# A change to a kernel

A Trainium2 kernel in raw Bass. Each change is traced through the code before it is run; then its result is given, and at the end why.

## The inputs

From the reference program:

~~~python
D_MODEL = 1024
BATCH = 1
SEQ = 128
DEPTH = 2
DEC_BATCH = 1
DEC_SEQ = 512
PAST_LEN = 128
GRID_W = 64
N_MIXERS = 2
N_MLA_LAYERS = (DEPTH + 1) // 2
N_NAT_LAYERS = DEPTH // 2
MLA_HEADS = 16
MLA_NOPE_DIM = 64
MLA_ROPE_DIM = 32
MLA_V_DIM = 64
MLA_Q_LORA = 384
MLA_KV_LORA = 256
MLA_IN_DIM = MLA_Q_LORA + MLA_KV_LORA + MLA_ROPE_DIM
MLA_SCALE = (MLA_NOPE_DIM + MLA_ROPE_DIM) ** -0.5
ROPE_THETA = 10000.0
NAT_HEADS = 16
NAT_HEAD_DIM = D_MODEL // NAT_HEADS
NAT_SCALE = NAT_HEAD_DIM ** -0.5
WIN_H = 8
WIN_W = 16
Q_COLS = WIN_W
K_COLS = 2 * WIN_W
N_COL_BLOCKS = GRID_W // Q_COLS
N_EXPERTS = 16
N_GROUPS = 4
EXPERTS_PER_GROUP = N_EXPERTS // N_GROUPS
TOPK_GROUPS = 1
TOP_K = 2
D_EXPERT = 256
Q_BLOCK = 128
NORM_EPS = 1e-6
NEG_INF = -1e30
kernel_name = 'hybrid_mla_natten_grouped_moe_diffusion_step'
~~~

The reference program's inputs, by name, type and shape:

~~~text
x_prompt: float32 [1, 128, 1024]
x_sample: float32 [1, 512, 1024]
cache_mla_ckv: float32 [1, 1, 128, 256]
cache_mla_krope: float32 [1, 1, 128, 32]
cache_nat_k: float32 [1, 1, 128, 16, 64]
cache_nat_v: float32 [1, 1, 128, 16, 64]
c: float32 [1, 1024]
c_ctx: float32 [1024]
w_ada: float32 [2, 1024, 6144]
b_ada: float32 [2, 6144]
norm_mix: float32 [2, 1024]
norm_ffn: float32 [2, 1024]
norm_final: float32 [1024]
mla_w_in: float32 [1, 1024, 672]
mla_q_norm: float32 [1, 384]
mla_w_uq: float32 [1, 384, 1536]
mla_kv_norm: float32 [1, 256]
mla_w_ukv: float32 [1, 256, 2048]
mla_w_o: float32 [1, 1024, 1024]
nat_w_qkv: float32 [1, 1024, 3072]
nat_rpb: float32 [1, 16, 15, 31]
nat_w_o: float32 [1, 1024, 1024]
w_router: float32 [1024, 16]
router_bias: float32 [16]
moe_w_gate: float32 [2, 16, 1024, 256]
moe_w_up: float32 [2, 16, 1024, 256]
moe_w_down: float32 [2, 16, 256, 1024]
~~~

## The kernel

This version passes the check below. Parts that the changes do not touch are left out, as marked.

~~~python
from contextlib import ExitStack
import numpy as np
import concourse.bass as bass
from concourse import mybir
F32 = mybir.dt.float32
I32 = mybir.dt.int32
U32 = mybir.dt.uint32
ALU = mybir.AluOpType
ACT = mybir.ActivationFunctionType
AXX = mybir.AxisListType.X
P = 128
D = 1024
KD = D // P
NT = 5
CTX = 4
TOK = NT * P
DEPTH = 2
# ... lines 18 to 25 left out
E, G4, DE = 16, 4, 256
# ... lines 27 to 35 left out
MAXT = E + XTILES
TILES = MAXT + 2
STAT = E - 1
NH = 768
MZ = 1340
C_ID, C_TRI, C_ONE = 0, 128, 256
C_MASK = 384
C_SPARE = 257
C_COS, C_SIN = 896, 960
C_TOK = 1024
# ... lines 46 to 52 left out
NCONST = 1083
K_IOTA, K_LT, K_STEP, K_BASE, K_FIRST = 0, 128, 384, 388, 404
# ... lines 55 to 89 left out
def build(nc, a, o):
    with ExitStack() as ctx:
        def sem(name):
            return ctx.enter_context(nc.semaphore(name))
        def sb(name, n, parts=P, dt=F32):
            return ctx.enter_context(nc.sbuf_tensor(name, [parts, n], dt))
        const = sb("const", NCONST)
        X = sb("resid", NT * D)
        W = sb("weights", 3 * 4096)
        HT = sb("ht", KD * TOK)
        R = sb("rows", 6 * D)
        BIG = sb("big", 20480)
# ... lines 102 to 108 left out
        rt = sb("route", 1340 + 96)
        rti = sb("slot_of", 6 * NT, P, U32)
        rtx = sb("tiles", 32, 1, I32)
# ... lines 112 to 116 left out
        ones = const[:, C_ONE:C_ONE + 1].to_broadcast([P, P])
        tri = const[:, C_TRI:C_TRI + P]
# ... lines 119 to 126 left out
        def big(off, n, k=None):
            assert off + n <= 20480
            v = BIG[:, off:off + n]
            return v if k is None else v.rearrange("p (k n) -> p k n", k=k)
        def bank(b, n=512, at=0):
            return PS[:, b * 512 + at:b * 512 + at + n]
        hT = HT[:, :].rearrange("p (k t) -> p k t", k=KD)
        OT = hT
        HB = [big(7296 + i * D, D) for i in range(NT)]
# ... lines 136 to 160 left out
        gat = HB[0:2]
        gatT = big(11776, D, KD)
# ... lines 163 to 166 left out
        grow = big(512, D)
        last_tok = big(1536, 13)
# ... lines 169 to 174 stand in the diff
        paid = big(10896, 4 * NT * TILES).rearrange("p (q x n) -> p q x n", x=2, n=TILES)
        vecs = big(7000, P)
# ... lines 177 to 180 left out
        rpbr = rpbs[:, ::-1, :]
        zero = big(3400, D)
# ... lines 183 to 189 stand in the diff
        modD = nc.dram_tensor("modrows", [DEPTH, 2, 6 * D], F32).ap()
        toepD = nc.dram_tensor("toeplitz", [H, 2 * ROWS, TLEN], F32).ap()
        hD, xD = ([nc.dram_tensor(f"{n}rows{l}", [TOK + P, D], F32).ap() for l in range(DEPTH)] for n in "hx")
        s_const, s_x, s_vec, s_par, s_ck = (sem(n) for n in ("const_in", "x_in", "vec_in", "gains_and_router_in", "mlacache_in"))
        s_yz, s_toep, s_toepd, s_rows = (sem(n) for n in (
            "scratch_zeroed", "toep_built", "toep_stored", "bias_rows_and_rpb_in"))
        s_vt, s_vc, s_cond, s_sg = (sem(n) for n in ("vec_transposed", "vec_copied", "cond_ready", "cond_sigmoid"))
        s_dve, s_pool, s_act = sem("dve_chain"), sem("pool_chain"), sem("act_chain")
        NORMS = ("m0", "f0", "m1", "f1", "fin")
        n_sd, n_rs, n_ha, n_hd, n_tr, n_ta, n_td = (sem(f"norm_{n}") for n in (
            "sqrt", "rstd", "scaled", "h_dve", "transposed", "hT_act", "hT_dve"))
        n_st = sem("norm_stored")
        STORED = ("f0", "f1", "fin")
        def stored(norm):
            return 16 * NT * (2, 4, 5)[STORED.index(norm)]
# ... lines 205 to 212 left out
        x_rdy = sem("x_ready")
        r_ab = sem("rows_in")
        r_g = sem("gates_in")
        m_mm, m_b, m_cp, m_st, m_tr, m_md = (sem(f"ada_{n}") for n in ("products", "bias_in", "rows", "stored", "transposed", "columns"))
        w_in = [sem(f"w_in{i}") for i in range(4)]
        w_used = [sem(f"w_used{i}") for i in range(3)] + [None]
        g_mm, g_ea, g_ed = (sem(f"products_{x}") for x in ("done", "taken_act", "taken_dve"))
        AT_MM = {"win": 0, "uq": 10, "wo0": 42, "vproj": 52, "wo1": 62}
        AT_EA = {"win": 0, "uq": 5, "vproj": 21}
        AT_ED = {"win": 0, "uq": 5, "wo0": 21, "vproj": 31, "wo1": 36}
        l_sd, l_rs, l_n, l_tr, l_ta, l_td, l_rope, l_qr, k_rc = (sem(n) for n in (
            "lat_sqrt", "lat_rstd", "lat_normed", "lat_transposed", "lat_T_act", "lat_T_dve",
            "k_rope_ready", "q_rope_ready", "krope_copied"))
        a_s, a_mx, a_ex, a_ri, a_pt, a_pa, a_pd, a_pv, a_oc, a_o = (sem(f"att_{n}") for n in (
            "scores", "max", "exp", "rinv", "pT", "pT_act", "pT_dve", "pv", "oT_raw", "oT"))
        k_mm, k_ea, k_ed, q_mm, q_ea = (sem(n) for n in ("kT_done", "kT_act", "kT_dve", "qT_done", "qT_act"))
# ... lines 229 to 234 left out
        b_in = [sem(f"bias_in{i}") for i in range(4)]
        b_ok = sem("bias_masked")
        qk_mm, qk_ea, qk_ed = sem("qkT_done"), sem("qkT_act"), sem("qkT_dve")
# ... lines 238 to 245 stand in the diff
        e_gw, e_dw, e_gi, e_ys = ([[sem(f"moe{l}_{n}{i}") for i in range(2)] for l in range(DEPTH)] for n in (
            "gateup_in", "down_in", "rows_in", "y_stored"))
        e_tab, e_next = ([sem(f"moe{l}_{n}") for l in range(DEPTH)] for n in ("tables_ready", "last_tiles_moved"))
        c_in = [sem(f"x_back{t}") for t in range(NT)]
        (e_tr, e_ta, e_td, e_gu, e_sg, e_ga, e_ac, e_at, e_ae, e_dn, e_gr, e_yd) = (
            [sem(f"moe{l}_{n}") for l in range(DEPTH)] for n in (
                "rowsT", "rowsT_act", "rowsT_dve", "gateup", "sigmoid", "silu", "acts", "actsT", "actsT_sbuf",
                "down", "gate_rows", "y_rows"))
        s_out = sem("outputs")
        e_gate = sem("gather_may_start")
# ... lines 256 to 290 left out
        def _(sp):
# ... lines 292 to 316 left out
            for l in range(DEPTH):
                def load_gu(n):
                    b = n % 5
                    sp.dma_start(GU[b], a["gu"][l][n]).then_inc(u_in[b], 16)
# ... lines 321 to 335 left out
                    load_gu(3)
                sp.wait_ge(w_used[2], static_done(2))
# ... lines 338 to 350 stand in the diff
                    sp.wait_ge(w_used[1], static_done(1))
                    load_gu(3)
                load_dn(3)
                sp.wait_ge(rr_lg, NT * (l + 1))
                load_gu(4)
                for n in range(5, STAT):
# ... lines 357 to 361 left out
                sp.wait_ge(rr_tab, l + 1)
# ... lines 363 to 372 left out
                sp.wait_ge(e_dn[l], trips * 2 + (STAT - 2))
# ... lines 374 to 390 left out
        def _(pool):
            chain = [0]
            def link(ins):
                chain[0] += 1
                ins.then_inc(s_pool, 1)
                pool.wait_ge(s_pool, chain[0])
# ... lines 397 to 454 left out
            def halves(v, nh):
# ... lines 456 to 471 left out
            def attention_1():
# ... lines 473 to 489 left out
                for j in range(2):
                    pool.wait_ge(g_ea, AT_EA["vproj"] + 5)
                    pool.wait_ge(g_ed, AT_ED["vproj"] + 5)
# ... lines 493 to 500 left out
            for l in range(DEPTH):
# ... lines 502 to 508 left out
                pool.dma_start(rk, a["const"][:, NCONST:]).then_inc(r_ab, 16)
                pool.wait_ge(x_rdy, hrow(s, NT))
                gates_in(s, l, 40)
                def rows_of(token, par):
                    pool.indirect_dma_start(gat[par], None, hD[l], bass.IndirectOffsetOnAxis(
# ... lines 514 to 524 stand in the diff
                                            yb[par], None, compute_op=ALU.add).then_inc(e_ys[l][par], 16)
                def last_token(n):
                    return last_tok[:, n:n + 1]
                def add_static(n):
# ... lines 529 to 531 left out
                    add_rows(tok_at[:, n:n + 1], n % 2)
                for n in range(3, STAT + 2):
                    if n == STAT:
                        pool.wait_ge(e_tab[l], 1)
                    pool.wait_ge(e_tr[l], n - 1)
# ... lines 537 to 540 left out
                if l == 1:
                    pool.wait_ge(rr_lg, NT * 2)
                    pool.dma_start(gfin, bass.AP(a["gfin"].tensor, 0, [[0, P], [1, D]])).then_inc(r_ab, 16)
                pool.wait_ge(rr_tab, l + 1)
                trips = pool.value_load(rtx[0:1, 31:32], min_val=1, max_val=5)
                with pool.Fori(0, trips) as i:
                    for j in range(2):
                        pool.wait_ge(e_tr[l], i * 2 + (STAT + 1 + j))
                        pool.nop().then_inc(e_gate, 1)
                        rows_of(last_token(3 + j), 1 - j)
                        pool.wait_ge(e_yd[l], i * 2 + (STAT + j))
                        pool.wait_ge(e_ys[l][1 - j], i * 16 + (112, 128)[j])
# ... lines 553 to 559 stand in the diff
                    pool.nop().then_inc(e_gate, 1)
                    pool.tensor_copy(last_tok[:, 0:11], moved_tok).then_inc(e_next[l], 1)
                    pool.wait_ge(e_next[l], i * 2 + 2)
                    pool.nop().then_inc(e_gate, 1)
                pool.wait_ge(e_yd[l], trips * 2 + STAT)
# ... lines 565 to 568 left out
        def _(pe):
# ... lines 570 to 593 left out
            def x_transposes(s, t):
                if s[0] == "f":
                    pe.wait_ge(n_hd, 2 * hrow(s, t + 1) - 1)
                else:
                    pe.wait_ge(n_ha, plain(s, t + 1))
                back = 1 if s[0] == "f" else 2
                if t >= back:
                    pe.wait_ge(n_ta, hcol(s, t + 1 - back))
                    pe.wait_ge(n_td, hcol(s, t + 1 - back))
                b = 0 if s[0] == "f" else 2 * (t % 2)
                for c in range(KD):
                    if s[0] == "f" and c == 4:
                        pe.wait_ge(n_hd, 2 * hrow(s, t + 1))
                    ins = transpose(bank(b, P, c * P), (HM if s == "m1" else HB)[t][:, c * P:(c + 1) * P])
                ins.then_inc(n_tr, 1)
            def logit_parts(l, t):
                s = f"f{l}"
                pe.wait_ge(n_ta, hcol(s, t + 1))
                pe.wait_ge(n_td, hcol(s, t + 1))
                if t == 0:
                    pe.wait_ge(s_par, 64)
                    pe.wait_ge(rr_m, (NT + 1) * l + 1)
                at = 3 * 512 + t % 2 * P
                for k in range(2):
                    for g in range(4):
                        n = 2 * g + k
                        ins = pe.matmul(PS[32 * g:32 * g + E, at:at + P], wrt[:, n * E:(n + 1) * E], hT[:, n, t * P:(t + 1) * P],
                                        start=(k == 0), stop=(k == 1))
                ins.then_inc(rr_lt, 1)
            def logits(l, t):
                pe.wait_ge(rr_lc, NT * l + t + 1)
# ... lines 625 to 651 stand in the diff
                    if u % 2 == 0:
                        pe.wait_ge(g_ea, AT_EA[name] + u // 2)
                    else:
                        pe.wait_ge(g_ed, AT_ED[name] + u // 2)
# ... lines 656 to 846 left out
            def out_projection(l):
                name = f"wo{l}"
# ... lines 849 to 851 left out
                for t in range(NT):
                    for j in range(2):
                        u = 2 * t + j
# ... lines 855 to 884 stand in the diff
                    pe.wait_ge(e_gi[l][par], gi)
# ... lines 886 to 899 stand in the diff
                    pe.wait_ge(e_ac[l], ready)
                    for c in range(2):
                        ins = transpose(bank(5, P, c * P), actv[:, c * P:(c + 1) * P])
                    ins.then_inc(e_at[l], 1)
                def down(b, w_in_, w_ready, tiles, free):
                    pe.wait_ge(w_in_, w_ready)
                    pe.wait_ge(e_ae[l], tiles)
                    if free is not None:
                        pe.wait_ge(e_yd[l], free)
                    w = DN[b].rearrange("p (k n) -> p k n", k=2)
                    for n in range(2):
# ... lines 911 to 920 stand in the diff
                    acts_T(n + 1)
                pe.wait_ge(rr_tab, l + 1)
                trips = pe.value_load(rtx[0:1, 31:32], min_val=1, max_val=5)
# ... lines 924 to 930 stand in the diff
                pe.wait_ge(e_dn[l], trips * 2 + STAT)
                pe.wait_ge(e_ta[l], trips * 2 + (STAT + 1))
                pe.wait_ge(e_td[l], trips * 2 + (STAT + 1))
            out_projection(0)
            moe(0)
            def v_unit(u):
                t, j = WIN[u]
                gemm_unit("vproj", u, 512, KD, lambda k: hT[:, k, t * P:(t + 1) * P], lambda k: wv[j][:, k, :])
# ... lines 939 to 941 left out
            for u, (t, j) in enumerate(WIN):
# ... lines 943 to 945 left out
                pe.wait_ge(n_td, hcol("m1", t + 1))
# ... lines 947 to 1047 left out
        def _(act):
            chain = [0]
            def link(ins):
                chain[0] += 1
                ins.then_inc(s_act, 1)
                act.wait_ge(s_act, chain[0])
            def rms(s, t):
# ... lines 1055 to 1057 left out
                act.activation(sd[:, t:t + 1], ss[:, t:t + 1], ACT.Sqrt, scale=1.0 / D, bias=const[:, C_EPS:C_EPS + 1]).then_inc(n_sd, 1)
            def scaled(s, t):
                act.wait_ge(n_rs, upto(s, t + 1))
                at = 50 + 5 * NORMS.index(s) + t
                act.activation((HM if s == "m1" else HB)[t], x_(t), ACT.Copy, scale=st[:, at:at + 1]).then_inc(n_ha, 1)
            def warm(func):
                act.activation(st[:, 140:141], const[:, C_EPS:C_EPS + 1], func)
            def f_stage(l):
                s = f"f{l}"
                def store(t):
                    act.wait_ge(n_hd, 2 * hrow(s, t + 1))
                    act.dma_start(hD[l][t * P:(t + 1) * P, :], HB[t]).then_inc(n_st, 16)
                def columns(t):
                    act.wait_ge(n_tr, upto(s, t + 1))
                    act.activation(hT[:, 0:4, t * P:(t + 1) * P], bank(0).rearrange("p (c n) -> p c n", c=4), ACT.Copy).then_inc(n_ta, 1)
                def scores(t):
                    act.wait_ge(rr_lg, NT * l + t + 1)
                    act.activation(rt[:, t * E:(t + 1) * E], bank(6, E, t * E), ACT.Sigmoid).then_inc(rr_sg, 1)
# ... lines 1076 to 1097 stand in the diff
                for t in range(NT + 2):
                    if t < NT:
                        act.wait_ge(c_in[t], 32)
                        rms("fin", t)
                    if t >= 2:
                        v = t - 2
                        act.wait_ge(n_ha, plain("fin", v + 1))
                        act.dma_start(o["y"][v * P:(v + 1) * P, :], HB[v]).then_inc(n_st, 16)
                act.wait_ge(n_st, stored("fin"))
# ... lines 1107 to 1109 left out
            act.activation(st[:, 144:160], vecT[:, 0:16], ACT.Sigmoid).then_inc(s_sg, 1)
            act.wait_ge(s_const, 16)
            for t in range(NT + 1):
# ... lines 1113 to 1115 left out
                if t >= 1:
                    v = t - 1
                    act.wait_ge(n_tr, v + 1)
                    act.activation(hT[:, 0:4, v * P:(v + 1) * P], bank(2 * (v % 2)).rearrange("p (c n) -> p c n", c=4), ACT.Copy).then_inc(n_ta, 1)
            act.wait_ge(n_ta, NT)
            act.wait_ge(n_td, NT)
# ... lines 1122 to 1195 left out
            def pT_out(l, w, dst, n):
# ... lines 1197 to 1200 left out
                act.activation(dst[:, 0:n], bank(4, n), ACT.Copy).then_inc(a_pa, 1)
            def o_out(l, w):
# ... lines 1203 to 1205 left out
                act.activation(OT[:, p, t * P:(t + 1) * P], bank(7, P, t * P if i else 0), ACT.Copy).then_inc(a_oc, 1)
# ... lines 1207 to 1209 left out
            for w in range(NW + 2):
# ... lines 1211 to 1224 left out
                if 1 <= w <= NW:
                    pT_out(0, w - 1, PTm[(w - 1) % 2], 512 if (w - 1) % NT else P)
# ... lines 1227 to 1241 stand in the diff
                act.wait_ge(rr_tab, l + 1)
                trips = act.value_load(rtx[0:1, 31:32], min_val=1, max_val=5)
                with act.Fori(0, trips) as i:
                    for j in range(2):
                        sigmoid(i * 2 + (STAT + 1 + j), i * 2 + (STAT + j))
                        rows_T(i * 2 + (STAT + 2 + j))
                warm(ACT.Sqrt)
# ... lines 1249 to 1254 left out
            def v_out(u):
                act.wait_ge(g_mm, AT_MM["vproj"] + u + 1)
                t, j = WIN[u]
                act.activation(nv[:, t, j * 512:(j + 1) * 512], bank(4), ACT.Copy).then_inc(g_ea, 1)
# ... lines 1259 to 1304 left out
        def _(dve):
            chain = [0]
            def link(ins):
                chain[0] += 1
                ins.then_inc(s_dve, 1)
                dve.wait_ge(s_dve, chain[0])
            def tt(dst, x, y, op):
                return dve.tensor_tensor(dst, x, y, op)
# ... lines 1313 to 1333 left out
            def mod_columns(i):
                l, j = divmod(i, 12)
                j = FRONT[j] if l == 0 else j
                k0 = j % 2 * 4
                dve.wait_ge(m_tr, col_rank(i) + 1)
                src = PS[:, mod_at(i):mod_at(i) + P].rearrange("p (g r) -> p r g", r=32)[:, 0:2, :]
                at = 16 + 24 * l
                dst = mod[:, j // 2, :, k0:k0 + 4]
                ins = tt(dst, src, vecT[:, at + 4 * j:at + 4 * j + 4].unsqueeze(1).to_broadcast([P, 2, 4]), ALU.add)
                if j >= 2:
                    link(ins)
                    gain = vecT[:, at + 16 + k0:at + 20 + k0].unsqueeze(1).to_broadcast([P, 2, 4])
                    ins = dve.scalar_tensor_tensor(out=dst, in0=dst, scalar=1.0, in1=gain, op0=ALU.add, op1=ALU.mult)
                ins.then_inc(m_md, 1)
# ... lines 1348 to 1479 left out
            def o_out(l, w):
# ... lines 1481 to 1484 left out
                tt(ot, ot, PS[:, RB:RB + P], ALU.mult).then_inc(a_o, 1)
            for w in range(NW + 2):
# ... lines 1487 to 1501 left out
                    pT_out(0, w - 1, PTm[(w - 1) % 2][:, 512:512 + n], PS[:, 5 * 512:5 * 512 + n])
                if w >= 2:
# ... lines 1504 to 1520 stand in the diff
            def f_stage(l):
# ... lines 1522 to 1524 left out
                def v3(at, n=80, t=NT):
                    return rt[:, at:at + n].rearrange("p (t e) -> p t e", t=t)
                sc, bi, ms, tm, pos = (v3(c) for c in (0, 80, 160, 560, 640))
                oh = [v3(320), v3(400)]
                M = v3(MZ)
                hi, lo = rs_[:, 0:8], rs_[:, 8:16]
# ... lines 1531 to 1544 stand in the diff
                    u = 2 * t + j
                    dve.wait_ge(g_mm, AT_MM[f"wo{l}"] + u + 1)
                    tt(tmpw[j], bank(4 + j), row(4 + t // CTX)[:, j * 512:(j + 1) * 512], ALU.mult).then_inc(g_ed, 1)
                    dve.wait_ge(g_ed, AT_ED[f"wo{l}"] + u + 1)
                    xs = x_(t)[:, j * 512:(j + 1) * 512]
                    ins = tt(xs, xs, tmpw[j], ALU.add)
                    if j == 1:
                        ins.then_inc(x_rdy, 1)
                def h_rows(t):
# ... lines 1554 to 1557 left out
                    for j in range(2):
# ... lines 1559 to 1561 left out
                        tt(HB[t][:, n], HB[t][:, n], row(2 + t // CTX)[:, n], ALU.add).then_inc(n_hd, 1)
                def columns(t):
                    dve.wait_ge(n_tr, upto(s, t + 1))
                    dve.tensor_copy(hT[:, 4:8, t * P:(t + 1) * P], bank(1).rearrange("p (c n) -> p c n", c=4)).then_inc(n_td, 1)
                def groups(t):
                    dve.wait_ge(rr_sg, NT * l + t + 1)
                    if t == 0:
                        dve.wait_ge(s_par, 64)
                    link(tt(bi[:, t, :], sc[:, t, :], rt[:, 1320:1336], ALU.add))
                    b = bi[:, t, :].rearrange("p (g q j) -> p g q j", q=2, j=2)
                    h4, l4 = (v.rearrange("p (g q) -> p g q", q=2) for v in (hi, lo))
                    tt(h4, b[:, :, :, 0], b[:, :, :, 1], ALU.max)
                    link(tt(l4, b[:, :, :, 0], b[:, :, :, 1], ALU.min))
                    tt(g_a, h4[:, :, 0], h4[:, :, 1], ALU.max)
                    tt(g_b, h4[:, :, 0], h4[:, :, 1], ALU.min)
                    link(tt(g_c, l4[:, :, 0], l4[:, :, 1], ALU.max))
                    link(tt(g_b, g_b, g_c, ALU.max))
                    link(tt(g_a, g_a, g_b, ALU.add))
                def first_max(dst, v, n, minus):
# ... lines 1581 to 1585 left out
                    else:
                        link(dve.tensor_scalar(dst, first[:, 0:n], km, None, ALU.is_equal))
                def choose(t):
                    first_max(gm, g_a, G4, True)
                    m = ms[:, t, :]
                    link(dve.scalar_tensor_tensor(out=m.rearrange("p (g j) -> p g j", j=4), in0=gm.unsqueeze(2).to_broadcast([P, G4, 4]), scalar=-NEG,
                                                  in1=bi[:, t, :].rearrange("p (g j) -> p g j", j=4), op0=ALU.mult, op1=ALU.add))
                    for c in range(2):
# ... lines 1594 to 1608 stand in the diff
                    h_rows(t)
# ... lines 1610 to 1618 stand in the diff
                link(reduce(sm[4], tm, ALU.add))
                link(tt(tm, oh[1], sc, ALU.mult))
# ... lines 1621 to 1645 stand in the diff
                link(dve.scalar_tensor_tensor(out=pos, in0=rank, scalar=float(P), in1=base.unsqueeze(1).to_broadcast([P, NT, E]),
                                              op0=ALU.is_ge, op1=ALU.mult))
# ... lines 1648 to 1654 stand in the diff
                link(dve.tensor_copy(rti[:, 0:n], rt[:, 960:970]))
# ... lines 1656 to 1670 stand in the diff
                link(dve.tensor_copy(tx[:, 0:E], const[0:1, C_I16:C_I16 + E]))
                link(dve.tensor_copy(tx[:, MAXT:MAXT + 5], const[0:1, C_FREE:C_FREE + 5]))
                cm = cmp_.rearrange("p (x e) -> p x e", x=XTILES)
                link(tt(cm, incl[0:1, :].unsqueeze(1).to_broadcast([1, XTILES, E]),
                        const[0:1, C_X9:C_X9 + XTILES].unsqueeze(2).to_broadcast([1, XTILES, E]), ALU.is_le))
                link(reduce(tx[:, E:MAXT], cm, ALU.add))
# ... lines 1677 to 1680 left out
                dve.tensor_copy(rtx[:, :], tx).then_inc(rr_tab, 1)
            def moe(l):
                def rows_T(ready):
                    dve.wait_ge(e_tr[l], ready)
                    dve.tensor_copy(gatT[:, 4:8, :], bank(4).rearrange("p (c n) -> p c n", c=4)).then_inc(e_td[l], 1)
                def acts(gate, ready, free):
                    dve.wait_ge(e_sg[l], ready)
                    tt(sig, sig, bank(0, DE), ALU.mult).then_inc(e_ga[l], 1)
                    dve.wait_ge(e_ga[l], ready)
                    if free is not None:
                        dve.wait_ge(e_at[l], free)
                    dve.scalar_tensor_tensor(out=actv, in0=sig, scalar=gate, in1=bank(0, DE, DE),
                                             op0=ALU.mult, op1=ALU.mult).then_inc(e_ac[l], 1)
                def acts_T(ready):
                    dve.wait_ge(e_at[l], ready)
# ... lines 1696 to 1848 left out
    ins = {n[3:]: nc.dram_tensor(n, v.shape, F32, kind="ExternalInput").ap() for n, v in arrays.items()}
# ... lines 1850 to 1857 left out
~~~

## The check

Each version is built for the chip and then run in the instruction-level simulator with its race detector on. The run must end, and the outputs must be finite and agree with the reference within bounds. A version can fail by a data race, a semaphore race, a deadlock, NaN or inf, wrong values, a read of memory that it has not written, or a refusal by the build. The simulator fills memory that was never written with NaN and refuses most reads of bytes that still belong to an earlier tile.

## Change 1, to the kernel above

~~~diff
--- before.py
+++ after.py
@@ -169,6 +169,7 @@
         moved_tok = big(1552, 11)
         last = big(1568, 26).rearrange("p (x n) -> p x n", x=2)
         moved = big(1600, 22).rearrange("p (x n) -> p x n", x=2)
+        first_tok = big(1632, 1)
         tok_at, gate_at = info[:, 0:STAT], info[:, STAT:2 * STAT]
         place = big(9344, 2 * NT * P).rearrange("p (q n) -> p q n", n=P)
         in_tile = big(10624, 2 * NT * TILES).rearrange("p (q n) -> p q n", n=TILES)
@@ -183,7 +184,8 @@
         rk = big(0, NK)
         hot = [big(at, NT * P).rearrange("p (t n) -> p t n", t=NT) for at in (512, 1152)]
         rs_ = big(1792, 128)
-        pay2 = big(1920, 4 * NT, NT)
+        pay2 = big(1920, NT)
+        upto_M = [rt[:, MZ:MZ + E]] + [big(6400 + t * E, E) for t in range(NT - 1)]
         GU = [big(2304, 4096), big(15616, 4096), W[:, 0:4096], W[:, 4096:8192], HT[:, 0:4096]]
         DN = [W[:, 8192:10240], W[:, 10240:12288], R[:, 0:2048], R[:, 2048:4096]]
         gfin = HT[:, 4096:4096 + D]
@@ -238,8 +240,8 @@
         kc_in, kc_tr, kc_ta, kc_td = sem("natcache_in"), sem("kc_ko_transposed"), sem("kcT_kout_act"), sem("kcT_kout_dve")
         ko_out = sem("kout_stored")
         vs_in = sem("v_shifted")
-        rr_lt, rr_lc, rr_lg, rr_sg, rr_m, rr_cnt, rr_tab, rr_hot, rr_info = (sem(n) for n in (
-            "logitsT_parts", "logitsT_copied", "logits", "scores", "choice", "ranks", "tile_table", "first_slots", "first_info"))
+        rr_lt, rr_lc, rr_lg, rr_sg, rr_m, rr_cnt, rr_tot, rr_tab, rr_hot, rr_info = (sem(n) for n in (
+            "logitsT_parts", "logitsT_copied", "logits", "scores", "choice", "ranks", "choices_summed", "tile_table", "first_slots", "first_info"))
         u_in = [sem(f"expert_gateup_in{i}") for i in range(5)]
         d_in = [sem(f"expert_down_in{i}") for i in range(4)]
         DNS = (4, 4, 3, 3)
@@ -338,13 +340,12 @@
                 load_dn(0)
                 if l == 0:
                     load_dn(1)
-                sp.wait_ge(e_gi[l][0], 16)
                 sp.wait_ge(e_gi[l][1], 16)
                 if l == 1:
                     load_dn(1)
                 sp.wait_ge(w_used[0], static_done(0))
                 load_gu(2)
-                sp.wait_ge(e_gi[l][0], 32)
+                sp.wait_ge(e_gi[l][0], 16)
                 sp.wait_ge(n_hd, 2 * hrow(f"f{l}", NT))
                 load_dn(2)
                 if l == 0:
@@ -514,11 +515,9 @@
                         ap=token.bitcast(U32), axis=0)).then_inc(e_gi[l][par], 16)
                 pool.wait_ge(n_st, stored(s))
                 pool.wait_ge(n_tr, upto(s, NT))
-                for k in range(2):
-                    pool.wait_ge(rr_info, 3 * l + k + 1)
-                    rows_of(tok_at[:, k:k + 1], k)
-                pool.wait_ge(rr_info, 3 * l + 3)
-                pool.wait_ge(e_tr[l], 1)
+                pool.wait_ge(rr_info, 2 * l + 1)
+                rows_of(first_tok, 1)
+                pool.wait_ge(rr_info, 2 * l + 2)
                 rows_of(tok_at[:, 2:3], 0)
                 def add_rows(token, par):
                     pool.indirect_dma_start(xD[l], bass.IndirectOffsetOnAxis(ap=token.bitcast(U32), axis=0),
@@ -553,7 +552,7 @@
                         pool.nop().then_inc(e_gate, 1)
                         add_rows(last_token(j), j)
                     pool.wait_ge(e_ys[l][1], i * 16 + 16 * 8)
-                    pool.wait_ge(e_gi[l][0], i * 16 + 16 * 10)
+                    pool.wait_ge(e_gi[l][0], i * 16 + 16 * 9)
                     pool.nop().then_inc(e_gate, 1)
                     pool.tensor_copy(moved_tok, last_tok[:, 2:13]).then_inc(e_next[l], 1)
                     pool.wait_ge(e_next[l], i * 2 + 1)
@@ -625,27 +624,42 @@
                 if t:
                     pe.wait_ge(rr_sg, NT * l + t)
                 pe.matmul(bank(6, E, t * E), lgT[t % 2], const[:, C_SEL:C_SEL + E], start=True, stop=True).then_inc(rr_lg, 1)
+            M = [rt[:, MZ + t * E:MZ + (t + 1) * E] for t in range(NT)]
             def counts(l, t):
                 pe.wait_ge(rr_m, (NT + 1) * l + t + 2)
-                M = rt[:, MZ + t * E:MZ + (t + 1) * E]
-                if t == 0:
-                    pe.matmul(bank(7, 96), ones, const[:, C_TRI:C_TRI + 1].to_broadcast([P, 96]), start=True, stop=False)
-                pe.matmul(bank(7, E, t * E), tri, M, start=False, stop=False)
-                ins = pe.matmul(bank(7, (NT - t) * E, (t + 1) * E), ones, M.unsqueeze(1).to_broadcast([P, NT - t, E]),
-                                start=False, stop=False)
-                if t == NT - 1:
-                    ins = pe.matmul(bank(7, 96), ones, const[:, C_TRI:C_TRI + 1].to_broadcast([P, 96]), start=False, stop=True)
-                ins.then_inc(rr_cnt, 1)
+                if t >= 2:
+                    pe.wait_ge(rr_hot, 7 * l + t)
+                if 1 <= t < NT - 1:
+                    pe.matmul(bank(7, E, t * E), ones, upto_M[t - 1], start=True, stop=False)
+                pe.matmul(bank(7, E, t * E), tri, M[t], start=(t == 0), stop=True).then_inc(rr_cnt, 1)
+            def totals(l):
+                pe.wait_ge(rr_tot, l + 1)
+                pe.matmul(bank(2, E, E), ones, upto_M[NT - 1], start=True, stop=True).then_inc(rr_cnt, 1)
+            def sums_below(l):
+                pe.matmul(bank(7, E, (NT - 1) * E), ones, upto_M[NT - 2], start=True, stop=False)
+            def zeroed(l):
+                for b in range(2):
+                    pe.wait_ge(g_ed, AT_ED[f"wo{l}"] + 2 * NT - 1 + b)
+                    pe.matmul(bank(4 + b), ones, const[:, C_TRI:C_TRI + 1].to_broadcast([P, 512]), start=True, stop=False)
+                    first_rows(l, (0, 1), (b,))
             def tile_tables(l):
-                pe.wait_ge(rr_hot, 3 * l + 3)
-                pe.wait_ge(rr_info, 3 * l + 2)
+                pe.wait_ge(rr_hot, 7 * l + 7)
                 for n in range(2 * NT):
                     ins = pe.matmul(bank(6, 2 * TILES), place[:, n, :], paid[:, n], start=(n == 0), stop=(n == 2 * NT - 1))
                 ins.then_inc(rr_cnt, 1)
-            def first_tokens(l, e):
-                pe.wait_ge(rr_hot, 3 * l + e + 1)
+            def first_rows(l, tiles, halves=(0, 1)):
+                for t in tiles:
+                    pe.wait_ge(rr_hot, 7 * l + t + 1)
+                    for b in halves:
+                        for c in range(4):
+                            k = 4 * b + c
+                            ins = pe.matmul(bank(4 + b, P, c * P), HB[t][:, k * P:(k + 1) * P], hot[0][:, t, :],
+                                            start=False, stop=(t == NT - 1 and c == 3))
+                return ins
+            def first_tokens(l):
+                pe.wait_ge(rr_hot, 7 * l + 6)
                 for t in range(NT):
-                    ins = pe.matmul(bank((2, 6)[e], 4), hot[e][:, t, :], pay2[:, t, :], start=(t == 0), stop=(t == NT - 1))
+                    ins = pe.matmul(bank(6, 1), hot[1][:, t, :], pay2[:, t:t + 1], start=(t == 0), stop=(t == NT - 1))
                 ins.then_inc(rr_cnt, 1)
             def gemm_unit(name, u, n, ks, lhs, rhs, done=None):
                 if u >= 2:
@@ -855,30 +869,41 @@
                         if u >= 2:
                             pe.wait_ge(g_ed, AT_ED[name] + u - 1)
                         for k in range(KD):
+                            if u == 2 * NT - 2 and k == 5:
+                                x_transposes(s, t - 1)
+                            if u == 2 * NT - 1 and k == 4:
+                                logits(l, t - 1)
                             ins = pe.matmul(bank(4 + j), OT[:, k, t * P:(t + 1) * P], w[j][:, k, :], start=(k == 0), stop=(k == KD - 1))
                         ins.then_inc(g_mm, 1)
                         if j == 0 and t:
                             if l == 0:
                                 mod_transpose(11 + t)
-                            x_transposes(s, t - 1)
-                    if t:
+                            if t < NT - 1:
+                                x_transposes(s, t - 1)
+                            else:
+                                logit_parts(l, t - 1)
+                    if 1 <= t < NT - 1:
                         logit_parts(l, t - 1)
                     if t >= 2:
                         counts(l, t - 2)
-                    if t:
+                    if 1 <= t < NT - 1:
                         logits(l, t - 1)
                     if l == 0 and t < 4:
                         ada(1, t)
                 pe.wait_ge(g_mm, AT_MM[name] + 2 * NT)
                 release(name, 0, 0)
                 release(name, 0, 1)
+                zeroed(l)
                 x_transposes(s, NT - 1)
+                counts(l, NT - 2)
                 logit_parts(l, NT - 1)
                 logits(l, NT - 1)
-                counts(l, NT - 2)
+                first_rows(l, (2, NT - 2))
+                sums_below(l)
                 counts(l, NT - 1)
-                for e in range(2):
-                    first_tokens(l, e)
+                first_rows(l, (NT - 1,)).then_inc(e_tr[l], 1)
+                first_tokens(l)
+                totals(l)
             def moe(l):
                 trips = None
                 def rows_T(par, gi):
@@ -886,14 +911,12 @@
                     for c in range(KD):
                         ins = transpose(bank(3, P, c * P), gat[par][:, c * P:(c + 1) * P])
                     ins.then_inc(e_tr[l], 1)
-                def gateup(b, w_in_, w_ready, rows_ready, tables=False):
+                def gateup(b, w_in_, w_ready, rows_ready):
                     pe.wait_ge(w_in_, w_ready)
                     pe.wait_ge(e_ta[l], rows_ready)
                     pe.wait_ge(e_td[l], rows_ready)
                     w = GU[b].rearrange("p (k n) -> p k n", k=KD)
                     for k in range(KD):
-                        if tables and k == 4:
-                            tile_tables(l)
                         ins = pe.matmul(bank(0), gatT[:, k, :], w[:, k, :], start=(k == 0), stop=(k == KD - 1))
                     ins.then_inc(e_gu[l], 1)
                 def acts_T(ready):
@@ -911,10 +934,11 @@
                         for k in range(2):
                             ins = pe.matmul(bank(1 + n), actT[:, k, :], w[:, k, n * 512:(n + 1) * 512], start=(k == 0), stop=(k == 1))
                     ins.then_inc(e_dn[l], 1)
-                rows_T(0, 16)
                 for n in range(STAT):
-                    gateup(n % 5, u_in[n % 5], 16 * (3 * l + n // 5 + 1), n + 1, n == 0)
-                    rows_T((n + 1) % 2, 16 * ((n + 1) // 2 + 1))
+                    gateup(n % 5, u_in[n % 5], 16 * (3 * l + n // 5 + 1), n + 1)
+                    if n == 0:
+                        tile_tables(l)
+                    rows_T((n + 1) % 2, 16 * (n // 2 + 1))
                     if n:
                         b = (n - 1) % 4
                         down(b, d_in[b], 16 * (DNS[b] * l + (n - 1) // 4 + 1), n, n - 1 or None)
@@ -924,7 +948,7 @@
                 with pe.Fori(0, trips) as i:
                     for j in range(2):
                         gateup(j, e_gw[l][j], i * 16 + 16, i * 2 + (STAT + 1 + j))
-                        rows_T(j, i * 16 + 16 * 9)
+                        rows_T(j, i * 16 + 16 * (8 + j))
                         down(2 + j, e_dw[l][j], i * 16 + 16, i * 2 + (STAT + j), i * 2 + (STAT - 1 + j))
                         acts_T(i * 2 + (STAT + 1 + j))
                 down(2, e_dw[l][0], trips * 16 + 16, trips * 2 + STAT, trips * 2 + (STAT - 1))
@@ -1076,22 +1100,29 @@
                 def parts(t):
                     act.wait_ge(rr_lt, NT * l + t + 1)
                     act.activation(lgT[t % 2], bank(3, P, t % 2 * P), ACT.Copy).then_inc(rr_lc, 1)
+                def columns_2(t):
+                    act.activation(hT[:, 4:8, t * P:(t + 1) * P], bank(1).rearrange("p (c n) -> p c n", c=4), ACT.Copy).then_inc(n_td, 1)
                 warm(ACT.Sqrt)
                 for t in range(NT):
                     if t:
                         store(t - 1)
                         columns(t - 1)
+                        if t == NT - 1:
+                            columns_2(t - 1)
                         parts(t - 1)
+                        if t == NT - 1:
+                            scores(t - 1)
+                            warm(ACT.Sqrt)
                     act.wait_ge(x_rdy, hrow(s, t + 1))
                     act.dma_start(xD[l][t * P:(t + 1) * P, :], x_(t)).then_inc(n_st, 16)
                     rms(s, t)
-                    if t:
+                    if 1 <= t < NT - 1:
                         scores(t - 1)
-                        if t < NT - 1:
-                            warm(ACT.Sqrt)
+                        warm(ACT.Sqrt)
+                warm(ACT.Sigmoid)
                 store(NT - 1)
                 columns(NT - 1)
-                act.activation(hT[:, 4:8, (NT - 1) * P:], bank(1).rearrange("p (c n) -> p c n", c=4), ACT.Copy).then_inc(n_td, 1)
+                columns_2(NT - 1)
                 parts(NT - 1)
                 scores(NT - 1)
             def norm_fin():
@@ -1227,15 +1258,16 @@
                 if w >= 2:
                     o_out(0, w - 2)
             def moe(l):
-                def rows_T(ready):
+                def rows_T(ready, b=3):
                     act.wait_ge(e_tr[l], ready)
-                    act.activation(gatT[:, 0:4, :], bank(3).rearrange("p (c n) -> p c n", c=4), ACT.Copy).then_inc(e_ta[l], 1)
+                    act.activation(gatT[:, 0:4, :], bank(b).rearrange("p (c n) -> p c n", c=4), ACT.Copy).then_inc(e_ta[l], 1)
                 def sigmoid(ready, free):
                     act.wait_ge(e_gu[l], ready)
                     if free is not None:
                         act.wait_ge(e_ga[l], free)
                     act.activation(sig, bank(0, DE), ACT.Sigmoid).then_inc(e_sg[l], 1)
-                rows_T(1)
+                act.wait_ge(n_st, stored(f"f{l}"))
+                rows_T(1, 4)
                 for n in range(STAT):
                     sigmoid(n + 1, n or None)
                     rows_T(n + 2)
@@ -1504,17 +1536,15 @@
                     o_out(0, w - 2)
                 if w < NW:
                     rinv(0, w)
-            def info_out(l, e):
-                b = (2, 6)[e]
-                dve.wait_ge(rr_cnt, 8 * l + 6 + e)
-                dve.tensor_copy(gate_at[:, e:e + 1], bank(b, 1, 1 + e))
-                dve.tensor_scalar(tok_at[:, e:e + 1].bitcast(U32), bank(b, 1), const[:, C_SPARE:C_SPARE + 1], 2048.0, ALU.min, ALU.add).then_inc(rr_info, 1)
+            def info_out(l):
+                dve.wait_ge(rr_cnt, 8 * l + 6)
+                dve.tensor_scalar(first_tok.bitcast(U32), bank(6, 1), const[:, C_SPARE:C_SPARE + 1], 2048.0, ALU.min, ALU.add).then_inc(rr_info, 1)
             def tables_out(l):
                 dve.wait_ge(rr_cnt, 8 * l + 8)
                 spare = const[:, C_SPARE:C_SPARE + 1]
                 toks, gates = bank(6, TILES), bank(6, TILES, TILES)
-                dve.tensor_scalar(tok_at[:, 2:].bitcast(U32), toks[:, 2:STAT], spare, 2048.0, ALU.min, ALU.add).then_inc(rr_info, 1)
-                dve.tensor_copy(gate_at[:, 2:], gates[:, 2:STAT])
+                dve.tensor_scalar(tok_at.bitcast(U32), toks[:, 0:STAT], spare, 2048.0, ALU.min, ALU.add).then_inc(rr_info, 1)
+                link(dve.tensor_copy(gate_at, gates[:, 0:STAT]))
                 for at in (last_tok, last[:, 0]):
                     dve.tensor_scalar(at.bitcast(U32), toks[:, STAT - 1:], spare, 2048.0, ALU.min, ALU.add)
                 dve.tensor_copy(last[:, 1], gates[:, STAT - 1:]).then_inc(e_tab[l], 1)
@@ -1531,14 +1561,14 @@
                 g_a, g_b, g_c, gm = (rs_[:, 16 + 4 * n:20 + 4 * n] for n in range(4))
                 key = rs_[:, 32:48]
                 mx, km = rs_[:, 48:49], rs_[:, 49:50]
-                u2 = rs_[:, 50:65].rearrange("p (t e) -> p t e", t=NT)
+                u2 = rs_[:, 50:60].rearrange("p (t e) -> p t e", t=NT)
                 sm = [rt[:, 920 + 5 * n:925 + 5 * n] for n in range(12)]
                 ext, base = (rt[:, 1000 + 16 * n:1016 + 16 * n] for n in range(2))
                 tx, cmp_, at = rt[0:1, 1100:1132], rt[0:1, 1140:1284], rt[:, 1290:1310]
                 wide = big(2048, 256)
                 first = rk[:, K_FIRST:K_FIRST + E]
                 rank = bank(7, 80).rearrange("p (t e) -> p t e", t=NT)
-                total = bank(7, E, NT * E)
+                total = bank(2, E, E)
                 def reduce(dst, src, op):
                     return dve.tensor_reduce(dst, src, AXX, op)
                 def x_half(t, j):
@@ -1594,15 +1624,31 @@
                         first_max(oh[c][:, t, :], m, E, False)
                         if c == 0:
                             link(dve.scalar_tensor_tensor(out=m, in0=oh[0][:, t, :], scalar=3 * NEG, in1=m, op0=ALU.mult, op1=ALU.add))
-                    tt(M[:, t, :], oh[0][:, t, :], oh[1][:, t, :], ALU.add).then_inc(rr_m, 1)
+                    ins = tt(M[:, t, :], oh[0][:, t, :], oh[1][:, t, :], ALU.add)
+                    if t in (0, NT - 1):
+                        ins.then_inc(rr_m, 1)
+                    else:
+                        link(ins)
+                        tt(upto_M[t], upto_M[t - 1], M[:, t, :], ALU.add).then_inc(rr_m, 1)
+                def first_places(t):
+                    dve.wait_ge(rr_cnt, 8 * l + max(t + 1, 2))
+                    link(dve.scalar_tensor_tensor(out=u2[:, t], in0=rank[:, t, 0:2], scalar=1.0, in1=M[:, t, 0:2], op0=ALU.add, op1=ALU.mult))
+                    dve.tensor_scalar(hot[0][:, t, :], rk[:, K_IOTA:K_IOTA + P], u2[:, t, 0:1], None, ALU.is_equal).then_inc(rr_hot, 1)
                 dve.memset(bank(3, 2 * P), 0.0).then_inc(rr_m, 1)
                 dve.wait_ge(r_g, 32 * (2 * l + 1))
                 for t in range(NT):
+                    if t == NT - 1:
+                        first_places(0)
+                        first_places(1)
                     x_half(t, 0)
-                    if t:
-                        if l == 0:
-                            mod_columns(11 + t)
+                    if t and l == 0:
+                        mod_columns(11 + t)
+                    if 1 <= t < NT - 1:
                         columns(t - 1)
+                    if t == NT - 1:
+                        first_places(2)
+                        groups(t - 1)
+                        choose(t - 1)
                     x_half(t, 1)
                     if l == 0 and t < 4:
                         mod_copy(12 + t)
@@ -1610,9 +1656,8 @@
                     if 1 <= t < NT - 1:
                         groups(t - 1)
                         choose(t - 1)
-                groups(NT - 2)
-                choose(NT - 2)
-                dve.tensor_scalar(pay2[:, :, 0], const[:, C_TOK:C_TOK + NT], 2048.0, None, ALU.subtract)
+                first_places(NT - 2)
+                dve.tensor_scalar(pay2, const[:, C_TOK:C_TOK + NT], 2048.0, None, ALU.subtract)
                 groups(NT - 1)
                 choose(NT - 1)
                 link(tt(tm, oh[0], sc, ALU.mult))
@@ -1621,25 +1666,24 @@
                 link(reduce(sm[5], tm, ALU.add))
                 link(tt(sm[6], sm[4], sm[5], ALU.add))
                 link(dve.reciprocal(sm[7], sm[6]))
-                dve.wait_ge(rr_m, (NT + 1) * (l + 1))
-                link(tt(pay2[:, :, 1:4], M[:, :, 0:3], sc[:, :, 0:3], ALU.mult))
-                tt(pay2[:, :, 1:4], pay2[:, :, 1:4], sm[7].unsqueeze(2).to_broadcast([P, NT, 3]), ALU.mult)
-                dve.wait_ge(rr_cnt, 8 * l + 5)
-                link(dve.scalar_tensor_tensor(out=u2, in0=rank[:, :, 0:3], scalar=1.0, in1=M[:, :, 0:3], op0=ALU.add, op1=ALU.mult))
-                def first_slots(e):
-                    for t in range(NT):
-                        ins = dve.tensor_scalar(hot[e][:, t, :], rk[:, K_IOTA:K_IOTA + P], u2[:, t, e:e + 1], None, ALU.is_equal)
-                    ins.then_inc(rr_hot, 1)
-                first_slots(0)
-                first_slots(1)
+                for c in range(2):
+                    tt(sm[10 + c], sm[4 + c], sm[7], ALU.mult)
+                first_places(NT - 1)
+                for t in range(NT):
+                    ins = dve.tensor_scalar(hot[1][:, t, :], rk[:, K_IOTA:K_IOTA + P], u2[:, t, 1:2], None, ALU.is_equal)
+                ins.then_inc(rr_hot, 1)
+                tt(upto_M[NT - 1], upto_M[NT - 2], M[:, NT - 1, :], ALU.add).then_inc(rr_tot, 1)
+                dve.wait_ge(n_st, stored(s))
+                dve.wait_ge(e_tr[l], 1)
+                dve.tensor_copy(gatT[:, 4:8, :], bank(5).rearrange("p (c n) -> p c n", c=4)).then_inc(e_td[l], 1)
+                info_out(l)
+                dve.wait_ge(rr_cnt, 8 * l + 7)
                 w3 = wide[:, 0:E * 4].rearrange("p (e j) -> p e j", j=4)
                 link(tt(w3, total.unsqueeze(2).to_broadcast([P, E, 4]), rk[:, K_STEP:K_STEP + 4].unsqueeze(1).to_broadcast([P, E, 4]), ALU.is_gt))
                 link(reduce(ext, w3, ALU.add))
                 w4 = wide.rearrange("p (e f) -> p e f", f=E)
                 link(tt(w4, rk[:, K_LT:K_LT + E * E].rearrange("p (e f) -> p e f", f=E), ext.unsqueeze(1).to_broadcast([P, E, E]), ALU.mult))
-                info_out(l, 0)
                 link(reduce(base, w4, ALU.add))
-                info_out(l, 1)
                 incl = rt[:, 1032:1048]
                 tt(incl, base, ext, ALU.add)
                 link(dve.scalar_tensor_tensor(out=base, in0=base, scalar=float(P), in1=rk[:, K_BASE:K_BASE + E], op0=ALU.mult, op1=ALU.add))
@@ -1648,7 +1692,6 @@
                 link(tt(pos, pos, rank, ALU.add))
                 link(tt(pos, pos, const[:, C_E128:C_E128 + E].unsqueeze(1).to_broadcast([P, NT, E]), ALU.add))
                 for c in range(2):
-                    tt(sm[10 + c], sm[4 + c], sm[7], ALU.mult)
                     link(tt(tm, oh[c], pos, ALU.mult))
                     link(reduce(sm[8 + c], tm, ALU.add))
                 n = 2 * NT
@@ -1656,15 +1699,12 @@
                 dve.tensor_scalar(rti[:, n:2 * n], rti[:, 0:n], 7, None, ALU.logical_shift_right)
                 link(dve.tensor_scalar(rti[:, 2 * n:], rti[:, 0:n], P - 1, None, ALU.bitwise_and))
                 link(dve.tensor_scalar(at, rti[:, n:], 1.0, None, ALU.add))
-                dve.wait_ge(n_st, stored(s))
                 link(tt(in_tile, rk[:, K_IOTA:K_IOTA + TILES].unsqueeze(1).to_broadcast([P, n, TILES]),
                         at[:, 0:n].unsqueeze(2).to_broadcast([P, n, TILES]), ALU.is_equal))
                 for c in range(2):
                     q = slice(c * NT, (c + 1) * NT)
-                    tt(paid[:, q, 0], in_tile[:, q], pay2[:, :, 0:1].to_broadcast([P, NT, TILES]), ALU.mult)
+                    tt(paid[:, q, 0], in_tile[:, q], pay2.unsqueeze(2).to_broadcast([P, NT, TILES]), ALU.mult)
                 tt(paid[:, :, 1], in_tile, rt[:, 970:980].unsqueeze(2).to_broadcast([P, n, TILES]), ALU.mult)
-                dve.wait_ge(e_tr[l], 1)
-                dve.tensor_copy(gatT[:, 4:8, :], bank(4).rearrange("p (c n) -> p c n", c=4)).then_inc(e_td[l], 1)
                 tt(place, rk[:, K_IOTA:K_IOTA + P].unsqueeze(1).to_broadcast([P, n, P]),
                    at[:, n:].unsqueeze(2).to_broadcast([P, n, P]), ALU.is_equal).then_inc(rr_hot, 1)
                 link(dve.memset(tx, 0.0))
~~~

### Trace

1. Hunks in order.
- `first_tok = big(1632, 1)` is new. `pay2` shrinks to [P,5]. `upto_M` is `rt[:, MZ:MZ+16]` plus four 16-wide slices at big 6400..6464.
- `rr_tot` is added; SP drops one `e_gi[l][0]` wait and lowers the other to 16.
- Pool gathers tile 1 through `first_tok` and tile 2 through `tok_at`; the loop constant goes from 160 to 144.
- PE: per-tile counts in bank 7, totals in bank 2, tile 0 built by one-hot matmuls in banks 4 and 5, `x_transposes(3)` and `logits(3)` inside the last gemm units, `tile_tables` after `gateup(0)`.
- ACT: `columns_2`, earlier scores(3), first `rows_T` from bank 4.
- DVE: `first_places`, running sums, one `info_out`, the gatT copy moved up, `tables_out` filling all of `tok_at` and `gate_at`.

2. Semaphore totals per layer.
- `rr_cnt`: five counts, `first_tokens` 6, `totals` 7, `tile_tables` 8. DVE waits 8l+6, +7 and +8, which match.
- `rr_hot`: five `first_places`, `hot[1]` 6, `place` 7.
- `rr_m`: memset plus five, so 6.
- `rr_info`: 2. `rr_tot`: 1, against `l + 1`.

3. Gather counts. Tile 0 no longer increments `e_gi[l][0]`.
- Tile 1 (n=0) waits parity 1 at 16. Tile 2 (n=1) waits parity 0 at 16. Tile 3 waits parity 1 at 32.
- n=13 takes tile 14, the seventh even gather: 16*(13//2+1)=112. n=14 takes tile 15: 128.
- In the loop, tile 16 is the eighth even gather, 128, and tile 17 the ninth odd one, 144: `16 * (8 + j)`. Pool's 144 on parity 0 is tile 18, the ninth.
- `e_tr` still rises once for tile 0, from `first_rows(l, (NT - 1,)).then_inc(e_tr[l], 1)`, so Pool's `e_tr >= n - 1` keeps its meaning.

4. Can the reordered tail deadlock?
- PE at u=8, k=5 runs `x_transposes(s, 3)`. It needs h_rows(3) and columns(2) from both engines; all are issued in their t=3 iterations. u=8 then completes.
- `logit_parts(3)` needs both halves of hT. ACT supplies them by columns(3) and `columns_2(3)`, before parts(3). `logits(3)` at u=9, k=4 needs `rr_lc` from parts(3) and `rr_sg` 3, so u=9 completes, then counts(2).
- DVE at t=4 runs first_places(0) and (1). They wait `rr_cnt` 2, from counts(0) and counts(1) in PE's t=2 and t=3. x_half(4,0) waits u=8. first_places(2) waits `rr_cnt` 3, from counts(2) after u=9, and of DVE's semaphores u=9 waits only for `g_ed` 8, from u=7.
- groups(3) needs scores(3), which ACT now issues before waiting on x_rdy for t=4. x_half(4,1) follows. No cycle here.

5. The tail after u=9.
- `zeroed` waits `g_ed` 9, then 10: u=8 and u=9 have left banks 4 and 5. Its `rr_hot` 1 and 2 were already given.
- x_transposes(4) waits h_rows(4). counts(3) waits `rr_m` 5 and `rr_hot` 3. DVE's first_places(3) follows h_rows(4) and waits `rr_cnt` 4.
- logits(4) feeds groups(4). `first_rows(l, (2, 3))` waits `rr_hot` 4, counts(4) `rr_m` 6, first_places(4) `rr_cnt` 5, first_rows(4) `rr_hot` 5. The chain advances.

6. Can DVE read bank 7 while PE writes it? The Trainium skill's PSUM page makes different columns of one bank collide too.
- counts(2) waits `rr_hot` 2 and counts(3) waits 3, so each follows the preceding reads.
- `sums_below` has no wait of its own, yet `first_rows(l, (2, NT - 2))` just ahead waits `rr_hot` 4, so first_places(3) has finished.

7. Are counts and accumulation right?
- counts(2) starts with ones × upto_M[1] = M0+M1, then adds tri × M2. counts(4) gets upto_M[3] through `sums_below`. `totals` uses upto_M[4].
- Each `start=True` clears the bank's bits, not its data, by the same page, and only finished columns lie there.
- In banks 4 and 5 one start writes zeros over all 512 columns and later matmuls add. Only the last column block carries `stop`; the skill says last_mm has no observable effect on hardware. The zero column of tri already served for bank 7.

8. Is the product tile 0 transposed? `HB[t][:, k*P...]` is stationary and `hot[0][:, t, :]` moving, so the output is [feature, slot]. Bank 4 holds k=0..3 and bank 5 k=4..7; ACT and DVE copy exactly those. Empty slots give zeros.

9. Overlays. HB[4] is 11392..12416 and gatT 11776..12800.
- DVE's gatT copy follows `dve.wait_ge(n_st, stored(s))` and `e_tr` 1; ACT waits the same two. All HB reads by PE and the stores are over.
- `place`, `in_tile` and `paid` lie on HB[2..4] and are written after that DVE point.
- Pool's gather into HB[1] waits `rr_info` 2l+1, issued after `e_tr` 1, so first_rows has read HB[1]. The HB[0] gather is later.

10. `first_tok` at 1632 lies inside hot[1] (1152..1792). `info_out` writes it after `rr_cnt` 8l+6, when first_tokens has read hot[1]. `last_tok` comes later still. hot[0] under `grow` is finished by `e_tr` 1.

11. Banks 6 and 2. first_tokens follows `rr_hot` 6, after groups(4) and so scores(4). tile_tables follows `rr_hot` 7, after info_out's read. Bank 2's `total` is read before `place`, while `down` comes after tile_tables.

12. `hot[0]` is now written before x_half(4,0) and rms(4). If `tmpw` or the rms scratch lay in 512..1152, this would clobber. Their definitions are left out. Other occupants of 6400..6464 are left out too; GU[0] ends exactly at 6400 and HB starts at 7296, so the printed views are clear.

13. Gates of tiles 0 and 1 now come only from `tables_out`. Its call site in DVE's moe is left out. `gate_at` is linked there, so a following acts reads it complete. `paid` uses rt 970:980, now computed before first_places(4), with links between.

14. DVE's own RAW. M[t] is linked before the running sum. u2 is linked before hot. upto_M[t-1] has many links behind it. u2's 50:60 gives [P,5,2]; `pay2.unsqueeze(2)` gives [P,5,27]. Shapes agree.

15. `n_td` now has two incrementing engines. PE's x_transposes(3) waits DVE's columns(2) before producing what ACT's `columns_2(3)` awaits, so the increments are ordered.

16. Weighing: no printed line yields a fault. The riskiest new access is the gatT write over HB[4], closed by the `n_st` and `e_tr[l]` waits on both engines. What remains is the unseen scratch placement and the tables_out call site. The forecast is a pass.

Verdict before the run: it passes the check (chance of passing: 77 in 100).

### Result

The version passed the check. It also gave the right result on a Trainium2 chip.

## Why change 1 passed

A near version failed with a data race:

~~~text
RaceCondition: Single-core race (core 0)
WRITE(big) without proper synchronization with prior op READ(big) that updates norm_stored to 160, but this WRITE only waited on norm_stored >= 0. The prior op is SDMA packets on HWDGE queue of Activation (qActDynamicHW) engines 0,1,2,3,4,5,6,7,8,9,10,11,12,13,14,15 (#14 on engine 0).
Prior Instruction I-8249 : ACT DMACopy wait:S[norm_h_dve]>=10 out=[dt.float32@hrows0_set+524288:[[1024, 128], [1, 1024]]] in=[dt.float32@big_set+11392:[[20480, 128], [1, 1024]]] queue=qActDynamicHW mode=Copy oob_is_err=True cce_op=AluOpType.bypass single_packet=False ant_dge_precooked=True  update:S[norm_stored]+=16
[cut]
~~~

From that version to this one:

~~~diff
--- before.py
+++ after.py
@@ -1267,4 +1267,5 @@
                         act.wait_ge(e_ga[l], free)
                     act.activation(sig, bank(0, DE), ACT.Sigmoid).then_inc(e_sg[l], 1)
+                act.wait_ge(n_st, stored(f"f{l}"))
                 rows_T(1, 4)
                 for n in range(STAT):
@@ -1673,4 +1674,5 @@
                 ins.then_inc(rr_hot, 1)
                 tt(upto_M[NT - 1], upto_M[NT - 2], M[:, NT - 1, :], ALU.add).then_inc(rr_tot, 1)
+                dve.wait_ge(n_st, stored(s))
                 dve.wait_ge(e_tr[l], 1)
                 dve.tensor_copy(gatT[:, 4:8, :], bank(5).rearrange("p (c n) -> p c n", c=4)).then_inc(e_td[l], 1)
@@ -1698,5 +1700,4 @@
                 link(dve.tensor_scalar(rti[:, 2 * n:], rti[:, 0:n], P - 1, None, ALU.bitwise_and))
                 link(dve.tensor_scalar(at, rti[:, n:], 1.0, None, ALU.add))
-                dve.wait_ge(n_st, stored(s))
                 link(tt(in_tile, rk[:, K_IOTA:K_IOTA + TILES].unsqueeze(1).to_broadcast([P, n, TILES]),
                         at[:, 0:n].unsqueeze(2).to_broadcast([P, n, TILES]), ALU.is_equal))
~~~

The riskiest access is the first write of `gatT` (big 11776 to 12800), which overlaps HB[4] (11392 to 12416). ACT's `store` DMA may still be reading HB[4].

Before the change, tile 0 came through Pool's gather. Pool waited `n_st`, PE's removed `rows_T(0, 16)` waited for that gather, and `e_tr` 1 therefore implied finished stores. Now `first_rows(l, (NT - 1,)).then_inc(e_tr[l], 1)` raises it from matmuls alone, so it says nothing about the DMA.

The two lines `act.wait_ge(n_st, stored(f"f{l}"))` and `dve.wait_ge(n_st, stored(s))` restore the order: 160 for f0, 320 for f1. Issuing the store on ACT's own queue does not help ACT. The rule is from the DMA skill page: only the full semaphore count shows that a DMA has landed.

The near version lacked the ACT wait and had DVE's wait only before `in_tile`. Its message names I-8249, reading big at 11392 and raising `norm_stored` to 160, against a write that waited only for 0. The writer's name is cut. It is likely one of the two `gatT` copies: ACT's 11776 to 12288 and DVE's 12288 to 12800 both overlap HB[4]. Which one is not shown.

The trace in hindsight. The forecast was right. Step 9 decided it, naming the `gatT` overlay on HB[4] and the `n_st` and `e_tr` waits; step 16 ranked it first.

Step 14, "M[t] is linked before the running sum", is false for tile 4: `choose` links only tiles 1 to 3. M[4] is ordered by `rr_m` 6, counts(4), then first_places(4)'s wait for `rr_cnt` 5.

Step 15, "`n_td` now has two incrementing engines", is false as a novelty: the removed ACT line already raised `n_td` for the last tile.

Steps 12 and 13 rested on left-out lines, the scratch placement and the `tables_out` call site. The pass settles both doubts for the simulator run, and the chip run gave the right result.

To carry over. When a gather is replaced by on-chip matmuls, list the DMA completions that its semaphore chain implied, and check that each engine overwriting the DMA's source buffer still waits for the full count.
